# A change to a kernel

A Trainium2 kernel in raw Bass. Each change is traced through the code before it is run; then its result is given, and at the end why.

## The inputs

From the reference program:

~~~python
D_MODEL = 2048
BATCH = 1
SEQ = 256
DEPTH = 1
HG_HEADS = 8
HG_KDIM = 128
HG_VDIM = 128
HG_QF = HG_HEADS * HG_KDIM
HG_WIDTH = HG_HEADS * HG_VDIM
HG_CHUNK = 64
AT_HEADS = 16
AT_KV_HEADS = 2
AT_HEAD_DIM = 64
AT_GROUP = AT_HEADS // AT_KV_HEADS
AT_WIDTH = AT_HEADS * AT_HEAD_DIM
AT_KV_WIDTH = AT_KV_HEADS * AT_HEAD_DIM
WINDOW = 128
BLOCK = 128
D_FF = 4 * D_MODEL
EPS = 1e-6
SPLIT_SIZES = (HG_QF, HG_QF, HG_WIDTH, HG_WIDTH, AT_WIDTH, AT_KV_WIDTH, AT_KV_WIDTH, D_MODEL, D_MODEL)
D_IN = sum(SPLIT_SIZES)
N_DIFF_HEADS = 8
DIFF_QK_DIM = 64
DIFF_V_DIM = 2 * DIFF_QK_DIM
N_DSA_HEADS = 8
DSA_HEAD_DIM = 128
N_IDX_HEADS = 16
IDX_DIM = 64
INDEX_TOPK = 256
D_FF_2 = ((8 * D_MODEL // 3 + 255) // 256) * 256
ROPE_THETA = 500000.0
ROPE_FRACTION = 4
Q_BLOCK = 128
ADA_CHUNKS = 6
RMS_EPS = 1e-6
DIFF_Q = N_DIFF_HEADS * 2 * DIFF_QK_DIM
DIFF_K = N_DIFF_HEADS * 2 * DIFF_QK_DIM
DIFF_V = N_DIFF_HEADS * DIFF_V_DIM
DSA_Q = N_DSA_HEADS * DSA_HEAD_DIM
IDX_K = IDX_DIM
def setup_inputs(seed=0):
    out = dict(first_inputs(seed))
    for name, value in second_inputs(seed + 1).items():
        if name != "x":
            out[name + "_2"] = value
    return out
def setup_inputs(seed=0):
    import zlib
    import numpy as np
    out = dict(_drawn_inputs(seed))
    spreads = {}
    factors = {'q_norm': 3.48,
     'k_norm': 3.366,
     'sinks': 6.792,
     'g_attn_pre_2': 3.259,
     'g_attn_post_2': 4.676,
     'g_ffn_pre_2': 3.479,
     'g_ffn_post_2': 4.841,
     'lambda_q1_2': 64.0,
     'lambda_k1_2': 200.0,
     'lambda_q2_2': 4.103,
     'g_diff_sub_2': 5.543}
    for name, (base, spread) in spreads.items():
        noise = np.random.default_rng([zlib.crc32(name.encode()), seed]).standard_normal(out[name].shape)
        drawn = base * np.exp(spread * noise) if base else spread * noise
        out[name] = __import__('jax').numpy.asarray(drawn.astype(out[name].dtype))
    for name, factor in factors.items():
        out[name] = (out[name] * factor).astype(out[name].dtype)
    return out
~~~

## The kernel

This version passes the check below. Parts that the changes do not touch are left out, as marked.

~~~python
from contextlib import ExitStack
import numpy as np
import concourse.bass as bass
from concourse import mybir
F32 = mybir.dt.float32
F32R = mybir.dt.float32r
I32 = mybir.dt.int32
ACT = mybir.ActivationFunctionType
ALU = mybir.AluOpType
AX = mybir.AxisListType
P = 128
T = 256
D = 2048
ND = D // P
# ... lines 15 to 22 left out
Z_DQ, Z_DK, Z_DV, Z_SQ, Z_SK, Z_SV, Z_IQ, Z_IKW, Z_IK, Z_FF2 = 0, 8, 16, 24, 32, 33, 34, 42, 43, 32
C_NMIX, C_NFFN, C_GAPRE, C_GAPOST, C_GFPRE, C_GFPOST, C_C, C_LB, C_HG, C_GD, C_QN, C_KN = (
# ... lines 25 to 28 left out
class Layer:
    def __init__(self, before, steps, wide=None):
        self.panel = before.panel + sum(before.steps) if before else 0
        self.step = before.step + before.wide if before else 0
        self.steps = steps
        self.wide = len(steps) if wide is None else wide
L1 = Layer(None, [4] * 11, wide=9)
LG = Layer(L1, [4] * 8, wide=0)
# ... lines 37 to 44 stand in the diff
LF2 = Layer(L8B, ([4] * 12) * 2 + [4] * 6 + [3] * 4, wide=0)
N_PANELS = LF2.panel + sum(LF2.steps)
N_HALVES = 2 * N_PANELS
# ... lines 48 to 52 left out
ADA_FOLDS_AT = [2 * L4.panel + 2, 2 * LF1.panel + 2]
for c in range(4):
    up = LF1.panel + 32 * c
# ... lines 56 to 71 left out
PANEL_INC = 64
N_VECTORS = 14
N_SMALL = 10
def build(nc, x, norm_mix, w_in, lb_logits, hg_norm, q_norm, k_norm, sinks, w_hg_out, w_at_out,
# ... lines 76 to 84 left out
    with ctx:
        base = 16512
        def at(name, shape, dt, kb):
            return nc.alloc_sbuf_tensor_at(name, shape, dt, offset=base + int(kb * 1024))
# ... lines 89 to 91 left out
        hs = at("hs", [P, ND, 2 * T], F32R, 64)
# ... lines 93 to 102 left out
        te = at("te", [P, 4, T], F32, 172)
# ... lines 104 to 107 left out
        mix_rows = at("mix_rows", [P, 2, D], F32, 124)
        f_rows = at("f_rows", [P, 2, D], F32, 124)
        ff_rows = at("ff_rows", [P, 2, D], F32, 156)
# ... lines 111 to 117 left out
        ident = at("ident", [P, P], F32, 199)
# ... lines 119 to 128 left out
        dup = at("dup", [P, 2, P], F32, 202.5)
# ... lines 130 to 166 left out
        iw = sm_cols[:, 224:256].rearrange("p (b n) -> p b n", b=2)
# ... lines 168 to 182 left out
        mixed_rows = at("mixed_rows", [P, 2, 2, 512], F32, 104)
        pt1 = at("pt1", [P, 4, 3 * P], F32, 112)
        vt1 = at("vt1", [P, 2, P], F32, 118)
# ... lines 186 to 191 stand in the diff
        posi = at("posi", [P, T], I32, 180)
        ang = at("ang", [P, T], F32, 181)
        rnd = at("rnd", [P, T], F32, 182)
        red = at("red", [P, T], F32, 183)
        ps = ctx.enter_context(nc.psum_tensor("ps", [P, 8, 512], F32))
        sems = {}
        def sem(name):
            if name not in sems:
                sems[name] = ctx.enter_context(nc.semaphore(name))
            return sems[name]
        raw_loaded = [sem(f"raw_loaded{i}") for i in range(RAW_SLOTS)]
        wh_ready, wl_ready, half_used = sem("wh_ready"), sem("wl_ready"), sem("half_used")
        tile_done, half_copied, tile_summed = sem("tile_done"), sem("half_copied"), sem("tile_summed")
        ada_loaded = [sem(f"ada_loaded{i}") for i in range(4)]
        across_done, across_copied, across_summed = sem("across_done"), sem("across_copied"), sem("across_summed")
# ... lines 207 to 214 left out
        G_HG, G_AT = 5376, 5376 + D
        @block.sync
        def _(sp):
            slots = raw[:].rearrange("p s (k n) -> p s k n", k=KT_PANEL)
            def load(p, slot, parts):
                sp.wait_ge(wl_ready, 2 * p + 2)
                for n, (c0, width, src) in enumerate(parts):
                    inc = 16 if n < len(parts) - 1 else PANEL_INC - 16 * n
                    sp.dma_start(slots[:, slot, :, c0:c0 + width], src).then_inc(raw_loaded[slot], inc)
# ... lines 224 to 226 left out
            def small(dst, src, signal=small_loaded):
                loads[signal] += 1
                sp.dma_start(dst, src).then_inc(signal, 16)
# ... lines 230 to 271 left out
            for s in range(8):
                c0 = (G_HG, G_AT)[s % 2] + 512 * (s // 2)
# ... lines 274 to 297 left out
            for s in range(11):
                for k in range(4):
                    w = ks(win2, k)
                    c0 = {0: 4352, 1: 4864}.get(s, (3072, 3584, 0, 512, 1024, 1536, 2048, 2560)[s - 3])
# ... lines 302 to 338 left out
        FILL_MIX, FILL_MIXED, FILL_FFN, FILL_A, FILL_ATT, FILL_F = range(6)
# ... lines 340 to 369 left out
        def bank(t, n):
            return 4 * (t % 2) + n
        @block.tensor
        def _(pe):
            def step(p, dp, t, dt, tiles, rhs, panels=4, split=None, after={}, done=0):
                pe.wait_ge(tile_summed, 4 * (t + dt) + 4)
                last = len(tiles) - 1
                for h in range(done, 2 * panels):
                    slot = (2 * p + h) % WH_SLOTS
                    if split is not None:
                        pe.wait_ge(split[0], split[1] + 2 * h + 2)
                    pe.wait_ge(wl_ready, 2 * (p + dp) + h + 9)
                    for n, (c0, m) in enumerate(tiles):
                        b = bank(t, n)
                        for kk in range(2):
                            k = 2 * h + kk
                            w0 = 512 * kk + c0
                            nc.tensor.matmul(ps[0:m, b, :], wh[:, slot, w0:w0 + m], rhs(n, k), start=k == 0, stop=False)
                        for kk in range(2):
                            k = 2 * h + kk
                            w0 = 512 * kk + c0
                            mm = nc.tensor.matmul(ps[0:m, b, 0:T], wl[:, slot, w0:w0 + m], rhs(n, k)[:, 0:T],
                                                  start=False, stop=k == 4 * panels - 1)
                        if h == 2 * panels - 1 and n < last:
                            mm.then_inc(tile_done, 1 if n < last - 1 else 4 - last)
                    mm.then_inc(half_used, 1)
                    if h in after:
                        after[h]()
            def first_half():
                pe.wait_ge(tile_summed, 4)
                pe.wait_ge(sem("hs_lo"), 2)
                pe.wait_ge(wh_ready, 1)
                for n, (c0, m) in enumerate(FULL):
                    for k in range(2):
                        nc.tensor.matmul(ps[:, n, :], wh[:, 0, 512 * k + c0:512 * k + c0 + m], hs[:, k, :],
                                         start=k == 0, stop=False)
                pe.wait_ge(wl_ready, 9)
                for n, (c0, m) in enumerate(FULL):
                    for k in range(2):
# ... lines 409 to 415 stand in the diff
                        pe.wait_ge(split[0], split[1] + 2 * h + 2)
# ... lines 417 to 427 stand in the diff
                    if i:
                        mm.then_inc(half_used, 1)
                    elif h == last:
                        mm.then_inc(done, 1)
                for h in range(last + 1 - apart):
                    weights(h)
                    tokens(h, 0)
                    tokens(h, 1)
                    if h in after:
                        after[h]()
                for i in range(2):
                    for h in range(last + 1 - apart, last + 1):
                        if i == 0:
                            weights(h)
                        tokens(h, i)
            FULL = [(0, P), (P, P), (2 * P, P), (3 * P, P)]
            def from_hs(n, k):
# ... lines 445 to 514 left out
            def factors_of_x():
                pe.wait_ge(sem("row_diagonal"), 2)
                pe.wait_ge(tile_summed, 12)
# ... lines 518 to 538 left out
            nc.tensor.transpose(ps[:, 3, 0:ND], rows2[0:ND, :], ident[0:ND, 0:ND]).then_inc(sem("vectors_turned"), 1)
# ... lines 540 to 542 left out
            step(0, 0, 0, 0, FULL, from_hs, split=(sem("hs_lo"), 0), done=1,
                 after=dict([(h, first_turn_after(2 + h)) for h in range(1, 5)] + [(5, last_turns)]))
# ... lines 545 to 552 left out
            for d in range(2):
                pe.wait_ge(tile_summed, 20 + 4 * d)
                across(16 + 4 * d, 4, 4 * d, normed_part)
            for s in range(6, 10):
                if s < 8:
                    pe.wait_ge(sem("v_ready"), 2 * s - 10)
                step(4 * s, 0, s - 2, 0, FULL, from_hs)
            def query_sums():
                pe.wait_ge(tile_summed, 4 * 9 + 4)
# ... lines 562 to 580 left out
            def hg_states(h):
# ... lines 582 to 585 left out
                else:
                    pe.wait_ge(sem("v_ready"), 4)
# ... lines 588 to 606 left out
            def keys_double():
# ... lines 608 to 612 left out
                mm.then_inc(sem("keys_doubled"), 1)
            def values_turn():
# ... lines 615 to 617 left out
                mm.then_inc(sem("v_turned"), 1)
# ... lines 619 to 638 left out
            def swa_mix(u):
                g, heads = unit_heads(u)
                pe.wait_ge(sem("v_ready"), 5)
                pe.wait_ge(SWA["pt_ready"], 2 * (u + 1))
                v = vt1[:, :, 64 * (g // 2):64 * (g // 2) + 64]
                for part in range(3):
                    for j, m in enumerate(heads):
                        dst = ps[half(m), 6, (0, P, P)[part]:(P, T, T)[part]]
# ... lines 647 to 650 left out
            def heads_of_first(n):
# ... lines 652 to 668 left out
                if n == 25:
                    pe.wait_ge(sem("v_ready"), 5)
# ... lines 671 to 681 left out
            for s in range(8):
                if s < 2:
                    pe.wait_ge(tile_summed, 4 * LY.step + 4 + 4 * s)
                else:
                    pe.wait_ge(sem("gate_copied"), 2 * s - 2)
                across(LG.panel + 4 * s, 4, (2, 0)[s % 2], normed_part,
                       after={h: heads_of_first_after(8 * s + h) for h in range(8)})
# ... lines 689 to 716 left out
            for d in range(4):
                if d in (0, 2):
                    pe.wait_ge(sem("hs_lo"), ND * FILL_MIXED + (12, 16)[d // 2])
                across(L4.panel + 4 * d, 4, (4, 6, 0, 2)[d], mixed_part,
                       split=(sem("hs_lo"), ND * FILL_MIXED) if d == 0 else None,
                       after={2: out_turn_after(d - 1) if d else mixed_turn_after(3)})
            def ffn_chunk(c):
                t = LF1.step + 4 * c
                for s in range(4):
# ... lines 726 to 731 left out
                    step(LF1.panel + 4 * s, 32 * c, t + s, 0, FULL, from_hs,
                         split=(sem("hs_lo"), ND * FILL_FFN) if (c, s) == (0, 0) else None,
                         after={1: out_turn_after(3), 4: factors_across} if (c, s) == (0, 0) else {})
                pe.wait_ge(tile_summed, 4 * (t + 4) + 4)
                for d in range(4):
                    if d == 2:
                        pe.wait_ge(tile_summed, 4 * (t + 4) + 8)
                    across(LF1.panel + 32 * c + 16 + 4 * d, 4, (4, 6, 0, 2)[d], ff_part,
                           split=(sem("ff_lo"), 16 * c) if d == 0 else None, apart=4 if (c, d) == (3, 3) else 0)
            for c in range(4):
# ... lines 742 to 760 stand in the diff
                    for qt in range(2):
                        for i in (4 * f + 2 * j, 4 * f + 2 * j + 1):
                            mm = nc.tensor.matmul(ps[:, 4 + i % 4, QT[qt]],
                                                  z[half(i), Z_IQ + i // 2, qt * P:(qt + 1) * P],
                                                  z[half(i), Z_IK, 0:KEYS[qt]], start=True, stop=True)
# ... lines 766 to 791 left out
            def dsa_mix(u):
                pe.wait_ge(DSA["pt_ready"], 2 * (u + 1))
                for j in range(2):
                    mix(ps[:, 6, j * T:(j + 1) * T], vts, pt1[:, 2 * (u % 2) + j, :]).then_inc(DSA["mixed"], 1)
# ... lines 796 to 804 left out
            def diff_turn(u):
# ... lines 806 to 810 left out
                for i in range(3):
                    mm = nc.tensor.transpose(ps[:, 6, i * P:(i + 1) * P], smw1[:, u % 4, 0, i * P:(i + 1) * P],
                                             ident[:])
# ... lines 814 to 820 stand in the diff
            def heads_of_second(n):
                if n == 25:
                    index_prepare()
# ... lines 824 to 845 left out
                    pe.wait_ge(sem("spread_loaded"), 3)
                    pair_spreads(PN_DIFF, (5, 6, 7, 4))
            pe.wait_ge(across_summed, 36)
# ... lines 849 to 859 stand in the diff
                    for n, (c0, m) in enumerate(FULL):
                        if h == 0 and i:
                            pe.wait_ge(sem("proj_copied"), 4 * i - 3 + n)
                        for kk in range(2):
                            k = 2 * h + kk
                            w0 = 512 * kk + c0
                            sums = ps[:, n, 0:T]
                            nc.tensor.matmul(sums, wh[:, slot, w0:w0 + m], hs[:, k, 0:T], start=k == 0, stop=False)
                            nc.tensor.matmul(sums, wl[:, slot, w0:w0 + m], hs[:, k, 0:T], start=False, stop=False)
                            mm = nc.tensor.matmul(sums, wh[:, slot, w0:w0 + m], hs[:, k, T:2 * T], start=False,
# ... lines 870 to 872 left out
                    mm.then_inc(half_used, 1)
# ... lines 874 to 876 left out
            def values_part(k, c0):
                return hs[:, k, c0:c0 + P]
            def dsa_part(k, c0):
                return hs[:, k, c0:c0 + P]
            def diff_part(k, c0):
                return hs[:, 8 + k, c0:c0 + P]
            def heads_after(n):
                return lambda: heads_of_second(n)
            for d in range(2):
                pe.wait_ge(sem("proj_copied"), 22 + 2 * d)
                across(L7V.panel + 4 * d, 4, 2 * d, values_part,
                       after={h: heads_after(72 + 8 * d + h) for h in range(8)})
# ... lines 889 to 895 stand in the diff
                       after={h: heads_after(88 + 4 * s + h) for h in range(4)})
            for s in range(4):
                if s < 2:
# ... lines 899 to 901 left out
                across(L8B.panel + 2 * s, 2, 2 * s, diff_part,
                       split=(sem("hs_lo"), ND * FILL_ATT + 8) if s == 0 else None, apart=4 if s == 3 else 0)
# ... lines 904 to 920 left out
            for c in range(3):
                up = LF2.panel + 48 * c
                steps, panels = (8, 4) if c < 2 else (6, 3)
                for s in range(steps):
# ... lines 925 to 934 left out
                    after = {h: turn_after(1, 3 + h) for h in range(5)} if g == 0 else {}
                    if s:
                        after = {2: hidden_turn_after(c, g - 1, 2 * s - 2)}
                    across(up + 4 * s, 4, 2 * (g % 2), normed_part,
                           split=(sem("hs_lo"), ND * FILL_F) if g == 0 else None, after=after, done=sem("gate_done"))
                last = 8 * c + steps - 1
                for d in range(4):
# ... lines 942 to 945 left out
                    across(up + 4 * steps + panels * d, panels, 2 * d, ff_part,
                           split=(ff2_lo, 16 * c) if d == 0 else None, apart=4 if (c, d) == (2, 3) else 0,
                           after={2: hidden_turn_after(c, last, 2 * steps - 2)} if d == 0 else {})
# ... lines 949 to 954 left out
        def _(act):
            def feed(h, dp):
# ... lines 957 to 963 left out
                act.wait_ge(half_used, h + 2 * dp + 1)
# ... lines 965 to 989 left out
            def copy_halves(t, dt, p_end, dp, widths=(P, P, P, P)):
                last = len(widths) - 1
                for n, m in enumerate(widths):
                    if n < last:
                        act.wait_ge(tile_done, 3 * (t + dt) + n + 1)
                    else:
                        act.wait_ge(half_used, 2 * (p_end + dp) + 4)
                    act.wait_ge(tile_summed, 4 * (t + dt) + n + 5)
                    nc.scalar.activation(te[0:m, n, :], ps[0:m, bank(t, n), T:2 * T], ACT.Copy
                                         ).then_inc(half_copied, 1 if n < 3 and n < last else 4 - n)
# ... lines 1000 to 1030 left out
            def hs_high(f, j):
                for k in (2 * j, 2 * j + 1):
                    act.wait_ge(sem("hs_value"), ND * f + k + 1)
                    nc.scalar.activation(hs[:, k, 0:T], ts[:, k % 4, :], ACT.Copy).then_inc(sem("hs_hi"), 1)
            def rows_out(a, p_end, b, dst, d):
                for r in range(2):
                    if r == 0:
                        act.wait_ge(across_done, a + 1)
                    else:
                        act.wait_ge(half_used, 2 * p_end + 4)
                    nc.scalar.activation(dst[:, r, 512 * d:512 * d + 512], ps[:, b + r, :], ACT.Copy
                                         ).then_inc(across_copied, 1)
            def pair_squares(ns):
                for n in ns:
                    if n >= 2:
                        act.wait_ge(sem("pair_summed"), n - 1)
                    t0 = pair_norms[n][0]
                    nc.scalar.activation(psq[:, n % 2, :, :], z[:, t0:t0 + 2, :], ACT.Square
                                         ).then_inc(sem("pair_squared"), 1)
            def pair_roots(ns, b):
# ... lines 1051 to 1053 left out
                nc.scalar.activation(rstd[0:64, 1, :], ps[0:64, b, 0:T], ACT.Sqrt, bias=eps[0:64, :],
                                     scale=1.0 / 64).then_inc(sem("set_rooted"), 1)
# ... lines 1056 to 1060 left out
            nc.scalar.activation(cols[:, 0:ND], ps[:, 3, 0:ND], ACT.Copy).then_inc(sem("cols_ready"), 1)
            def x_square(t):
# ... lines 1063 to 1066 left out
                if t:
                    act.wait_ge(sem("x_squared"), 2)
                    nc.scalar.activation(x_root, x_sum, ACT.Sqrt, bias=eps, scale=1.0 / D).then_inc(sem("x_rooted"), 1)
            def first_high(j):
                act.wait_ge(sem("xn_turned"), j + 1)
                for a in range(2):
                    k = 2 * j + a
                    nc.scalar.activation(hs[:, k, 0:T], ps[:, 4 + j % 4, a * T:(a + 1) * T], ACT.Copy,
                                         scale=cols[:, C_NMIX + k:C_NMIX + k + 1]).then_inc(sem("hs_hi"), 1)
# ... lines 1076 to 1122 left out
            def hg_values(d):
                for i in range(2):
# ... lines 1125 to 1128 left out
                    nc.scalar.activation(z[:, Z_HI + 4 * d:Z_HI + 4 * d + 4, i * P:(i + 1) * P],
                                         ps[:, 4 * d + i, :].rearrange("p (h c) -> p h c", h=4), ACT.Copy,
                                         scale=x_root[:, i:i + 1]).then_inc(sem("v_ready"), 1)
# ... lines 1132 to 1146 left out
            for s in range(6, 11):
                for h in range(8):
# ... lines 1149 to 1166 left out
                    if (s, h) == (10, 1):
                        act.wait_ge(tile_summed, 4 * 7 + 12)
# ... lines 1169 to 1179 left out
            def keys_out(t0, n, count, b):
                act.wait_ge(sem("keys_doubled"), count)
                nc.scalar.activation(z[:, t0:t0 + n, :], ps[:, b, 0:n * T].rearrange("p (a t) -> p a t", a=n),
                                     ACT.Copy).then_inc(sem("keys_ready"), 1)
            def hg_token(h):
# ... lines 1185 to 1187 left out
                nc.scalar.activation(tok[:, h % 2, :, :], ps[:, 4, 0:T].rearrange("p (a c) -> p a c", a=2),
                                     ACT.Copy).then_inc(sem("hg_tok"), 1)
# ... lines 1190 to 1207 left out
            def swa_high(u):
                act.wait_ge(sem("ohg_lo"), 8)
                act.wait_ge(SWA["mixed"], 2 * (u + 1))
                nc.scalar.activation(oat[:, u, 0:T], ps[:, 6, 0:T], ACT.Copy).then_inc(SWA["out_hi"], 1)
            def heads_of_first(n):
                if n % 2 == 0 and 0 <= (n - 2) // 2 < 8:
                    hg_token((n - 2) // 2)
                if n == 20:
                    keys_out(Z_AK, 2, 1, 4)
                    act.wait_ge(sem("keys_ready"), 1)
# ... lines 1218 to 1225 left out
                if n == 24:
                    act.wait_ge(sem("v_turned"), 1)
                    nc.scalar.activation(vt1[:], ps[:, 7, 0:2 * P].rearrange("p (a c) -> p a c", a=2), ACT.Copy
                                         ).then_inc(sem("v_ready"), 1)
                if n == 28:
                    for h in range(8):
                        act.wait_ge(sem("hg_gated"), h // 2 + 1)
                        nc.scalar.activation(ohg[:, h, 0:T], z[:, Z_HI + h, :], ACT.Copy).then_inc(sem("ohg_hi"), 1)
# ... lines 1234 to 1239 left out
            def gates_out(s):
                if s:
                    act.wait_ge(sem("gate_stored"), 16 * s)
                for i in range(2):
                    if i == 0:
                        act.wait_ge(across_done, s + 3)
                    else:
                        act.wait_ge(half_used, 2 * (LG.panel + 4 * s) + 12)
# ... lines 1248 to 1334 left out
            act.dma_start(mask[:], k_causal).then_inc(sem("masks_loaded"), 16)
            def rope_roll(r):
                t0, n, w = ropes[r]
# ... lines 1338 to 1347 stand in the diff
                    act.wait_ge(sem("rope_sin"), r - 3)
                rows = roll_rows(w)
                for i, (to, frm, count) in enumerate(rows):
                    act.dma_start(rolled[to:to + count, r % 4, 0:n, :], z[frm:frm + count, t0:t0 + n, :]
# ... lines 1352 to 1377 left out
            def diff_pt(u):
# ... lines 1379 to 1382 left out
                nc.scalar.activation(pt1[:, u % 2, :], ps[:, 6, 0:3 * P], ACT.Copy).then_inc(DIFF["pt_ready"], 1)
            def diff_high(u):
                act.wait_ge(DIFF["mixed"], u + 1)
                nc.scalar.activation(z[:, Z_DV + u, :], ps[:, 7, 0:T], ACT.Copy).then_inc(DIFF["out_hi"], 1)
            def attention_high(tiles):
                for j in tiles:
                    src = z[:, (Z_SQ if j < 8 else Z_DV - 8) + j, :]
# ... lines 1390 to 1401 stand in the diff
                    rope_roll(ROLL_AT[n])
                if 33 <= n < 49 and (n - 33) % 4 < 2:
                    first = (n - 33) // 4 * 4 + (n - 33) % 4 * 2
# ... lines 1405 to 1410 left out
                if n == 88:
                    act.wait_ge(sem("row_spilled"), 16)
                    act.wait_ge(sem("hs_lo"), ND * FILL_ATT + 8)
                    act.dma_start(ga_row[:], row_spill[0:1, :].to_broadcast([P, D])).then_inc(sem("row_loaded"), 16)
# ... lines 1415 to 1420 left out
                if 81 <= n < 85:
                    act.wait_ge(DSA["out_hi"], 4)
                    act.wait_ge(half_used, 2 * (L7V.panel + 4) + n - 81 + 5)
# ... lines 1424 to 1427 left out
                if n == 90:
                    act.wait_ge(sem("spread_in"), 48)
                    nc.scalar.activation(spread[:], spread_in2[:], ACT.Copy).then_inc(sem("spread_loaded"), 1)
# ... lines 1431 to 1443 left out
                if n == 98:
                    pair_roots(PN_DIFF, 4)
                if n == 100:
# ... lines 1447 to 1457 stand in the diff
                        act.wait_ge(sem("proj_done"), 3 * i + n + 1)
                    else:
                        act.wait_ge(half_used, 2 * (L7N.panel + 4 * i + 4) + 4)
                    nc.scalar.activation(z[:, narrow_tile(i, n), :], ps[:, n, 0:T], ACT.Copy
                                         ).then_inc(sem("proj_copied"), 1)
            for i in range(6):
                p = L7N.panel + 4 * i
                for h in range(8):
                    if h == 7:
                        narrow_out(i)
                    feed(2 * p + h + 4, 0)
                    heads_of_second(2 * (p - L7.panel) + h)
            def values_out(d):
# ... lines 1471 to 1477 stand in the diff
                                         ps[:, 2 * d + i, :].rearrange("p (h c) -> p h c", h=4), ACT.Copy
                                         ).then_inc(sem("v_ready"), 1)
            for d in range(2):
                p = L7V.panel + 4 * d
                for h in range(8):
# ... lines 1483 to 1485 left out
                    heads_of_second(2 * (p - L7.panel) + h)
            for s in range(4):
                p = L8A.panel + 2 * s
                for h in range(4):
                    feed(2 * p + h + 4, 0)
# ... lines 1491 to 1497 stand in the diff
                    feed(2 * p + h + 4, 0)
                    if s and h == 1:
                        row_squares(R_MIXED, mix_rows, s - 1, across_summed, 38 + 2 * s)
            last = 8 * R_MIXED
            row_squares(R_MIXED, mix_rows, 2, across_summed, 44)
            row_square(last + 6, R_MIXED, mix_rows, 3, 0, across_summed, 47)
            row_roots(R_MIXED, 4, FIRST)
            feed(2 * LF2.panel, 0)
# ... lines 1506 to 1523 left out
            def gated(p, g, u):
# ... lines 1525 to 1530 left out
                for i in range(2):
                    if i == 0:
                        act.wait_ge(sem("gate_done"), g + 1)
                    else:
                        act.wait_ge(half_used, 2 * p + 12)
# ... lines 1536 to 1539 left out
            for c in range(2):
                for s in range(8):
                    gated(LF2.panel + 48 * c + 4 * s, 8 * c + s, 2 * s)
                for d in range(4):
                    p = LF2.panel + 48 * c + 32 + 4 * d
                    for h in range(8):
# ... lines 1546 to 1550 left out
                            act.dma_start(row_spill[1].rearrange("(j p) -> p j", p=P), gf, allow_slow_non_contiguous=True
                                          ).then_inc(sem("row_spilled"), 16)
                        if (c, d, h) == (1, 3, 0):
                            act.wait_ge(sem("row_spilled"), 32)
# ... lines 1555 to 1561 stand in the diff
                p = LF2.panel + 120 + 3 * d
                for h in range(6):
                    feed(2 * p + h + 4, 0)
# ... lines 1565 to 1567 left out
                    if d and h == 1:
                        row_squares(R_FF, ff_rows, d - 1, across_summed, 54 + 2 * d)
            row_square(8 * R_FF + 6, R_FF, ff_rows, 3, 0, across_summed, 63)
# ... lines 1571 to 1578 left out
        def _(dve):
# ... lines 1580 to 1609 left out
            def ada_fold(chunk):
# ... lines 1611 to 1614 left out
                nc.vector.tensor_reduce(ada_part[:].rearrange("p i j -> p j i"),
                                        ada_turned[:].rearrange("p (j i c) -> p j i c", i=4, c=32), AX.X, ALU.add
                                        ).then_inc(ada_folded, 1)
            def ada_close(chunk):
                dve.wait_ge(ada_back, 64 * (chunk + 1))
# ... lines 1620 to 1629 stand in the diff
                    nc.vector.tensor_tensor(dst, ps[:, bank(t, n), 0:T], te[:, n, :], ALU.add).then_inc(sem("dve_part"), 1)
                for n, dst in enumerate(tiles):
                    dve.wait_ge(sem("dve_part"), 4 * t + n + 1)
                    nc.vector.tensor_tensor(dst, dst, rstd[:, 0, :], ALU.mult
                                            ).then_inc(tile_summed, 1 if n < len(tiles) - 1 else 4 - n)
            def sums_of_x(tiles):
                for n, dst in enumerate(tiles):
                    total(0, 0, n, dst)
            def scale_first(tiles):
                dve.wait_ge(sem("rooted"), 1)
                dve.wait_ge(tile_summed, 12)
                for n, dst in enumerate(tiles):
                    nc.vector.tensor_tensor(dst, dst, rstd[:, 0, :], ALU.mult).then_inc(sem("dve_part"), 1)
            def summed(t, dt, n):
                dve.wait_ge(tile_summed, 4 * (t + dt) + n + 9)
# ... lines 1645 to 1667 left out
            def row_add(a, p_end, b, dst, src, d, r):
                if r == 0:
                    dve.wait_ge(across_done, a + 1)
                else:
                    dve.wait_ge(half_used, 2 * p_end + 4)
                c = slice(512 * d, 512 * d + 512)
                nc.vector.tensor_tensor(dst[:, r, c], src[:, r, c], ps[:, b + r, :], ALU.add).then_inc(across_summed, 1)
            def rows_add(a, p_end, b, dst, src, d):
                for r in range(2):
                    row_add(a, p_end, b, dst, src, d, r)
# ... lines 1678 to 1681 left out
            def rows_reduce(i, squares, tokens=slice(0, 2)):
                dve.wait_ge(sem("row_squared"), squares)
                nc.vector.tensor_reduce(row_sum[i][:, tokens], row_sq[i].rearrange("p (r d) -> p r d", r=2)[:, tokens, :],
                                        AX.X, ALU.add).then_inc(sem("row_reduced"), 1)
# ... lines 1686 to 1689 left out
            FILLS = [(R_A, x_rows, a_rows, a1, mod[:, 0:ND], FILL_A), (R_F, x_back, f_rows, a2, mod[:, 48:48 + ND], FILL_F)]
            def rows_normed(f, q, r):
                i, src, dst, _, _, _ = FILLS[f]
# ... lines 1693 to 1730 left out
            def pair_scale(ns, banks, part=None):
                for i, n in enumerate(ns):
                    if part is not None and n not in part:
                        continue
                    t0, _, _, gain = pair_norms[n]
# ... lines 1736 to 1744 left out
            nc.vector.memset(m8[:, 0, 2:4], 0.0).then_inc(half_used, WH_SLOTS)
            nc.vector.memset(m8[:, 0, 4:6], 0.0).then_inc(tile_summed, 8)
# ... lines 1747 to 2092 left out
            def rope_parts(r):
                t0, n, w = ropes[r]
# ... lines 2095 to 2103 left out
            def rope_add(r):
                t0, n, _ = ropes[r]
                dve.wait_ge(sem("rope_cos"), r + 1)
                nc.vector.tensor_tensor(z[:, t0:t0 + n, :], z[:, t0:t0 + n, :], ts[:, 2 * (r % 2):2 * (r % 2) + n, :],
                                        ALU.add).then_inc(sem("rope_done"), 1)
            def index_add(i):
                dve.wait_ge(sem("idx_relu"), i + 1)
                for qt in range(2):
                    if i:
                        dve.wait_ge(sem("idx_added"), 2 * i + qt - 1)
                    nc.vector.scalar_tensor_tensor(out=sc[:, QT[qt]], in0=rl[:, i % 4, QT[qt]],
                                                   scalar=iw[:, qt, i:i + 1], in1=sc[:, QT[qt]],
                                                   op0=ALU.mult, op1=ALU.add).then_inc(sem("idx_added"), 1)
# ... lines 2117 to 2136 left out
            def mask_and_max(v, u, scale, add):
                b = u % 4
                for j in range(2):
                    dve.wait_ge(v["scored"], 2 * u + j + 1)
                    nc.vector.scalar_tensor_tensor(out=smw1[:, b, j, :], in0=ps[:, 4 + j, 0:SC], scalar=scale,
                                                   in1=add[:], op0=ALU.mult, op1=ALU.add).then_inc(v["masked"], 1)
# ... lines 2143 to 2164 left out
            def diff_weigh(u):
# ... lines 2166 to 2173 left out
                for qt in range(2):
                    p1, p2 = smw1[:, b, 0, QT[qt]], smw1[:, b, 1, QT[qt]]
                    dve.wait_ge(DIFF["weighted"], 4 * u + qt + 1)
                    nc.vector.scalar_tensor_tensor(out=p1, in0=p1, scalar=rs4[:, b, qt:qt + 1], in1=p2,
                                                   op0=ALU.mult, op1=ALU.add).then_inc(DIFF["weighted"], 1)
# ... lines 2179 to 2184 left out
            def heads_of_second(n):
# ... lines 2186 to 2193 left out
                if n == 32:
                    modulate(a2, 64, C_GFPRE, 1.0)
                    modulate(ga, 32, C_GAPOST, 0.0)
# ... lines 2197 to 2203 stand in the diff
                    pick(n - 50)
                if n == 58:
                    select()
# ... lines 2207 to 2221 left out
            for s in range(3):
                for h in range(8):
                    feed(2 * (L7.panel + 4 * s) + h + 4, 0)
                    heads_of_second(8 * s + h)
                if s == 0:
                    dve.wait_ge(sem("xt_spilled"), 64)
# ... lines 2228 to 2236 stand in the diff
            def mixed_gain(d, r, count):
                rows_gain(mix_rows, ga_row, d, r, count)
            def mixed_into_x(r):
                for d in range(4):
                    c = slice(512 * d, 512 * d + 512)
                    dve.wait_ge(sem("row_gained"), 2 * d + r + 1)
                    nc.vector.scalar_tensor_tensor(out=x_back[:, r, c], in0=mix_rows[:, r, c],
                                                   scalar=row_root[R_MIXED][:, r:r + 1], in1=x_back[:, r, c],
                                                   op0=ALU.mult, op1=ALU.add).then_inc(sem("row_updated"), 1)
            last = 8 * R_MIXED
            for s in range(3):
                p = L8B.panel + 2 * s
                for h in range(4):
                    feed(2 * p + h + 4, 0)
                    if s and h == 2:
                        if s == 1:
                            dve.wait_ge(sem("row_loaded"), 16)
# ... lines 2254 to 2270 stand in the diff
            rows_invert(R_MIXED, 5, OTHERS)
            rows_reduce(R_F, last + 11, FIRST)
            mixed_into_x(1)
# ... lines 2274 to 2298 left out
            for c in range(2):
                for s in range(8):
                    gated(LF2.panel + 48 * c + 4 * s, 8 * c + s, 2 * s)
                for d in range(4):
                    p = LF2.panel + 48 * c + 32 + 4 * d
                    for h in range(8):
# ... lines 2305 to 2307 left out
                        if (c, d, h) == (1, 1, 0):
                            dve.wait_ge(ada_read, 12)
                            modulate(gf, 80, C_GFPOST, 0.0)
# ... lines 2311 to 2317 stand in the diff
                for d in range(4):
                    c = slice(512 * d, 512 * d + 512)
                    dve.wait_ge(sem("row_gained"), 8 + 2 * d + r + 1)
                    nc.vector.scalar_tensor_tensor(out=x_back[:, r, c], in0=ff_rows[:, r, c],
                                                   scalar=row_root[R_FF][:, r:r + 1], in1=x_back[:, r, c],
                                                   op0=ALU.mult, op1=ALU.add).then_inc(sem("row_updated"), 1)
            last = 8 * R_FF
            for d in range(4):
                p = LF2.panel + 120 + 3 * d
                for h in range(6):
# ... lines 2328 to 2330 left out
                    if d and h == 2:
                        if d == 1:
                            dve.wait_ge(sem("row_loaded"), 32)
# ... lines 2334 to 2346 stand in the diff
            ff_into_x(1)
    return nc
def constants():
# ... lines 2350 to 2353 left out
    for w, width in enumerate((64, 128)):
        n = width // 4
# ... lines 2356 to 2396 left out
~~~

## The check

Each version is built for the chip and then run in the instruction-level simulator with its race detector on. The run must end, and the outputs must be finite and agree with the reference within bounds. A version can fail by a data race, a semaphore race, a deadlock, NaN or inf, wrong values, a read of memory that it has not written, or a refusal by the build. The simulator fills memory that was never written with NaN and refuses most reads of bytes that still belong to an earlier tile.

## Change 1, to the kernel above

~~~diff
--- before.py
+++ after.py
@@ -37,8 +37,9 @@
 LY = Layer(LG, [4] * 4, wide=0)
 L4 = Layer(LY, [4] * 4, wide=0)
 LF1 = Layer(L4, [4] * 32, wide=16)
-L7 = Layer(LF1, [4] * 3)
-L7N = Layer(L7, [4] * 6, wide=0)
+L7 = Layer(LF1, [4] * 2)
+L7S = Layer(L7, [4], wide=0)
+L7N = Layer(L7S, [4] * 6, wide=0)
 L7V = Layer(L7N, [4] * 2, wide=0)
 L8A = Layer(L7V, [2] * 4, wide=0)
 L8B = Layer(L8A, [2] * 4, wide=0)
@@ -186,6 +187,7 @@
         vtd = at("vtd", [P, 2, 8, P], F32, 172)
         vts = at("vts", [P, 2, P], F32, 121)
         rl = at("rl", [P, 4, SC], F32, 112)
+        short_rows = at("short_rows", [P, 2, T], F32, 108)
         sc = at("sc", [P, SC], F32, 118)
         selm = at("selm", [P, SC], F32, 119.5)
         rolled = at("rolled", [P, 4, 2, T], F32, 184)
@@ -409,7 +411,7 @@
                         mm = nc.tensor.matmul(ps[:, n, 0:T], wl[:, 0, 512 * k + c0:512 * k + c0 + m], hs[:, k, 0:T],
                                               start=False, stop=False)
                 mm.then_inc(half_used, 1)
-            def across(p, panels, b, lhs, split=None, after={}, apart=0, done=across_done):
+            def across(p, panels, b, lhs, split=None, after={}, apart=0, done=across_done, width=512):
                 last = 2 * panels - 1
                 def weights(h):
                     if split is not None:
@@ -417,11 +419,11 @@
                     pe.wait_ge(wl_ready, 2 * p + h + 9)
                 def tokens(h, i):
                     slot = (2 * p + h) % WH_SLOTS
-                    sums = ps[:, b + i, :]
+                    sums = ps[:, b + i, 0:width]
                     for kk in range(2):
                         k = 2 * h + kk
                         hi, lo = lhs(k, i * P), lhs(k, T + i * P)
-                        w = slice(512 * kk, 512 * kk + 512)
+                        w = slice(512 * kk, 512 * kk + width)
                         nc.tensor.matmul(sums, hi, wh[:, slot, w], start=k == 0, stop=False)
                         nc.tensor.matmul(sums, hi, wl[:, slot, w], start=False, stop=False)
                         mm = nc.tensor.matmul(sums, lo, wh[:, slot, w], start=False, stop=k == 2 * last + 1)
@@ -742,19 +744,16 @@
                 ffn_chunk(c)
             rows_turns(0)
             def index_prepare():
-                pe.wait_ge(tile_summed, 4 * L8B.step + 8)
-                nc.tensor.matmul(ps[:, 7, 0:T], dup[0:64, 0, :], z[0:64, Z_IKW, :], start=True, stop=True
-                                 ).then_inc(sem("keys_doubled"), 1)
-                for kt in range(2):
-                    nc.tensor.transpose(ps[:, 6, kt * P:(kt + 1) * P], z[:, Z_SV, kt * P:(kt + 1) * P], ident[:])
-                    mm = nc.tensor.transpose(ps[:, 6, 2 * P + 16 * kt:2 * P + 16 * kt + 16],
-                                             z[64:80, Z_IKW, kt * P:(kt + 1) * P], ident[64:80, 64:80])
-                mm.then_inc(sem("v_turned"), 1)
+                pe.wait_ge(sem("v_ready"), 13)
+                for a in range(2):
+                    for i in range(2):
+                        mm = nc.tensor.transpose(ps[:, 7, a * T + i * P:a * T + (i + 1) * P],
+                                                 short_rows[:, i, a * P:(a + 1) * P], ident[:])
+                mm.then_inc(sem("keys_doubled"), 1)
             def index_scores(f):
                 if f == 0:
                     pe.wait_ge(sem("rope_done"), 6)
-                    pe.wait_ge(sem("v_ready"), 7)
-                    pe.wait_ge(sem("keys_ready"), 2)
+                    pe.wait_ge(sem("keys_ready"), 3)
                 else:
                     pe.wait_ge(sem("idx_relu"), 4 * f)
                 for j in range(2):
@@ -814,7 +813,7 @@
                 mm.then_inc(DIFF["turned"], 1)
             def diff_mix(u):
                 pe.wait_ge(DIFF["pt_ready"], u + 1)
-                pe.wait_ge(sem("v_ready"), 9 if u < 4 else 11)
+                pe.wait_ge(sem("v_ready"), 15 if u < 4 else 17)
                 if u:
                     pe.wait_ge(DIFF["out_hi"], u)
                 mix(ps[:, 7, 0:T], vtd[:, :, u, :], pt1[:, u % 2, :]).then_inc(DIFF["mixed"], 1)
@@ -849,11 +848,14 @@
             step(L7.panel, 0, L7.step, 0, FULL, from_hs, split=(sem("hs_lo"), ND * FILL_A),
                  after={h: turn_after(0, 3 + h) for h in range(5)})
             step(L7.panel + 4, 0, L7.step + 1, 0, FULL, from_hs)
-            step(L7.panel + 8, 0, L7.step + 2, 0, FULL[:2] + [(2 * P, 80)], from_hs)
+            pe.wait_ge(tile_summed, 4 * L7.step + 12)
+            def short_part(k, c0):
+                return hs[:, k, c0:c0 + P]
+            across(L7S.panel, 4, bank(L7.step, 0), short_part, width=336)
             def narrow_step(i):
                 p = L7N.panel + 4 * i
                 if i == 0:
-                    pe.wait_ge(tile_summed, 4 * L8B.step + 4)
+                    pe.wait_ge(tile_summed, 4 * L8B.step + 8)
                 for h in range(8):
                     slot = (2 * p + h) % WH_SLOTS
                     pe.wait_ge(wl_ready, 2 * p + h + 9)
@@ -889,7 +891,7 @@
             pe.wait_ge(sem("hs_lo"), ND * FILL_ATT + 8)
             for s in range(4):
                 if s < 2:
-                    pe.wait_ge(sem("v_ready"), 9 + 2 * s)
+                    pe.wait_ge(sem("v_ready"), 15 + 2 * s)
                 else:
                     pe.wait_ge(across_copied, 2 * s - 2)
                 across(L8A.panel + 2 * s, 2, 2 * (s % 2), dsa_part,
@@ -1338,10 +1340,8 @@
                 act.wait_ge(sem("rolled_clear"), 1)
                 if r < 4:
                     act.wait_ge(tile_summed, 4 * (L7.step + r // 2) + 12)
-                elif r == 4:
-                    act.wait_ge(tile_summed, 4 * L8B.step + 8)
-                elif r == 5:
-                    act.wait_ge(sem("keys_ready"), 2)
+                elif r < 6:
+                    act.wait_ge(sem("keys_ready"), r - 2)
                 else:
                     act.wait_ge(sem("proj_copied"), 2 * (r - 5))
                 if r >= 4:
@@ -1390,12 +1390,10 @@
                     nc.scalar.activation(hs[:, j, 0:T], src, ACT.Copy).then_inc(sem("hs_hi"), 1)
             def heads_of_second(n):
                 if n == 25:
-                    keys_out(Z_IK, 1, 2, 7)
-                    act.wait_ge(sem("v_turned"), 2)
-                    nc.scalar.activation(vts[:], ps[:, 6, 0:2 * P].rearrange("p (a c) -> p a c", a=2), ACT.Copy
-                                         ).then_inc(sem("v_ready"), 1)
-                    nc.scalar.activation(iw, ps[:, 6, 2 * P:2 * P + 32].rearrange("p (a c) -> p a c", a=2), ACT.Copy,
-                                         scale=1.0 / 32).then_inc(sem("v_ready"), 1)
+                    act.wait_ge(sem("keys_doubled"), 2)
+                    for a, t0 in enumerate((Z_SK, Z_IK)):
+                        nc.scalar.activation(z[:, t0, :], ps[:, 7, a * T:(a + 1) * T], ACT.Copy
+                                             ).then_inc(sem("keys_ready"), 1)
                 if n < 5:
                     hs_high(0, 3 + n)
                 if n in ROLL_AT:
@@ -1447,11 +1445,28 @@
                     for j in range(4):
                         act.wait_ge(sem("pair_normed"), 10 + j)
                         attention_high((8 + 2 * j, 9 + 2 * j))
+            def short_out():
+                for i in range(2):
+                    if i == 0:
+                        act.wait_ge(across_done, 39)
+                    else:
+                        act.wait_ge(half_used, 2 * (L7S.panel + 4) + 4)
+                    sums = ps[:, bank(L7.step, 0) + i, :]
+                    nc.scalar.activation(short_rows[:, i, 0:P], sums[:, 0:P], ACT.Copy).then_inc(sem("v_ready"), 1)
+                    nc.scalar.activation(short_rows[:, i, P:T].rearrange("p (a c) -> p a c", a=2),
+                                         sums[:, T:T + 64].unsqueeze(1).to_broadcast([P, 2, 64]), ACT.Copy
+                                         ).then_inc(sem("v_ready"), 1)
+                    nc.scalar.activation(vts[:, i, :], sums[:, P:T], ACT.Copy).then_inc(sem("v_ready"), 1)
+                    nc.scalar.activation(iw[:, i, :], sums[:, T + 64:T + 80], ACT.Copy, scale=1.0 / 32
+                                         ).then_inc(sem("v_ready"), 1)
             for s in range(3):
                 for h in range(8):
                     feed(2 * (L7.panel + 4 * s) + h + 4, 0)
                     heads_of_second(8 * s + h)
-                copy_halves(L7.step + s, 0, L7.panel + 4 * s + 4, 0, widths=(P,) * 4 if s < 2 else (P, P, 80))
+                if s < 2:
+                    copy_halves(L7.step + s, 0, L7.panel + 4 * s + 4, 0)
+                else:
+                    short_out()
             def narrow_out(i):
                 for n in range(4):
                     if n < 3:
@@ -1471,7 +1486,7 @@
                 act.wait_ge(sem("rope_done"), 18)
                 for i in range(2):
                     if i == 0:
-                        act.wait_ge(across_done, 39 + d)
+                        act.wait_ge(across_done, 40 + d)
                     else:
                         act.wait_ge(half_used, 2 * (L7V.panel + 4 * d) + 12)
                     nc.scalar.activation(vtd[:, i, 4 * d:4 * d + 4, :],
@@ -1491,7 +1506,7 @@
                     heads_of_second(2 * (p - L7.panel) + h)
                 if s == 0:
                     act.wait_ge(DIFF["scored"], 16)
-                rows_out(40 + s, p + 2, 2 * (s % 2), mix_rows, s)
+                rows_out(41 + s, p + 2, 2 * (s % 2), mix_rows, s)
             for s in range(4):
                 p = L8B.panel + 2 * s
                 for h in range(4 if s < 3 else 0):
@@ -1555,7 +1570,7 @@
                             act.dma_start(gf_row[:], row_spill[1:2, :].to_broadcast([P, D])
                                           ).then_inc(sem("row_loaded"), 16)
                     if c == 0:
-                        rows_out(48 + d, p + 4, 2 * d, ff_rows, d)
+                        rows_out(49 + d, p + 4, 2 * d, ff_rows, d)
             for s in range(6):
                 gated(LF2.panel + 96 + 4 * s, 16 + s, 2 * s)
             for d in range(4):
@@ -1620,10 +1635,9 @@
                 sums = mod[:, 8 * chunk:8 * chunk + 8]
                 link(nc.vector.tensor_reduce(sums, ada_quarters[:].rearrange("p r j -> p j r"), AX.X, ALU.add))
                 nc.vector.tensor_tensor(sums, sums, bada[:, 8 * chunk:8 * chunk + 8], ALU.add).then_inc(ada_read, 1)
-            def total(t, dt, n, dst, m=P, inc=1):
+            def total(t, dt, n, dst):
                 dve.wait_ge(half_copied, 4 * (t + dt) + n + 1)
-                nc.vector.tensor_tensor(dst, ps[0:m, bank(t, n), 0:T], te[0:m, n, :], ALU.add
-                                        ).then_inc(tile_summed, inc)
+                nc.vector.tensor_tensor(dst, ps[:, bank(t, n), 0:T], te[:, n, :], ALU.add).then_inc(tile_summed, 1)
             def totals_of_x(t, tiles):
                 for n, dst in enumerate(tiles):
                     dve.wait_ge(half_copied, 4 * t + n + 1)
@@ -2197,7 +2211,7 @@
                     nc.vector.memset(row_sum[R_MIXED], 0.0).then_inc(sem("gain_ready"), 1)
                     dve.wait_ge(sem("masks_loaded"), 64)
                     link(nc.vector.tensor_copy(sc[:], mask[:]))
-                    dve.wait_ge(sem("v_ready"), 7)
+                    dve.wait_ge(sem("v_ready"), 13)
                 if 34 <= n < 50:
                     index_add(n - 34)
                 if 50 <= n < 58:
@@ -2228,9 +2242,6 @@
                 if s < 2:
                     for n in range(4):
                         total(L7.step + s, 0, n, z[:, Z_IQ + 4 * s + n, :])
-                else:
-                    for n, (t0, m) in enumerate(((Z_SK, P), (Z_SV, P), (Z_IKW, 80))):
-                        total(L7.step + s, 0, n, z[0:m, t0, :], m=m, inc=2 if m < P else 1)
             for n in range(24, 104):
                 feed(2 * L7.panel + n + 4, 0)
                 heads_of_second(n)
@@ -2254,17 +2265,17 @@
                         for r in range(2):
                             mixed_gain(s - 1, r, last + 2 * s - 1 + r)
                 dve.wait_ge(across_copied, 2 * s + 2)
-                rows_add(44 + s, p + 2, 2 * s, mix_rows, mix_rows, s)
+                rows_add(45 + s, p + 2, 2 * s, mix_rows, mix_rows, s)
             for r in range(2):
                 mixed_gain(2, r, last + 5 + r)
             dve.wait_ge(across_copied, 8)
-            row_add(47, LF2.panel, 6, mix_rows, mix_rows, 3, 0)
+            row_add(48, LF2.panel, 6, mix_rows, mix_rows, 3, 0)
             rows_reduce(R_MIXED, last + 7, FIRST)
             mixed_gain(3, 0, last + 7)
             rows_invert(R_MIXED, 4, FIRST)
             dve.wait_ge(sem("xt_reloaded"), 32)
             mixed_into_x(0)
-            row_add(47, LF2.panel, 6, mix_rows, mix_rows, 3, 1)
+            row_add(48, LF2.panel, 6, mix_rows, mix_rows, 3, 1)
             feed(2 * LF2.panel, 0)
             rows_reduce(R_MIXED, last + 12, OTHERS)
             mixed_gain(3, 1, last + 12)
@@ -2311,7 +2322,7 @@
                             nc.vector.memset(row_sum[R_FF], 0.0).then_inc(sem("gain_ready"), 1)
                     if c:
                         dve.wait_ge(across_copied, 8 + 2 * d + 2)
-                        rows_add(52 + d, p + 4, 2 * d, ff_rows, ff_rows, d)
+                        rows_add(53 + d, p + 4, 2 * d, ff_rows, ff_rows, d)
             for s in range(6):
                 gated(LF2.panel + 96 + 4 * s, 16 + s, 2 * s)
             def ff_into_x(r):
@@ -2334,13 +2345,13 @@
                         for r in range(2):
                             rows_gain(ff_rows, gf_row, d - 1, r, last + 2 * d - 1 + r)
                 if d < 3:
-                    rows_add(56 + d, p + 3, 2 * d, ff_rows, ff_rows, d)
-            row_add(59, N_PANELS, 6, ff_rows, ff_rows, 3, 0)
+                    rows_add(57 + d, p + 3, 2 * d, ff_rows, ff_rows, d)
+            row_add(60, N_PANELS, 6, ff_rows, ff_rows, 3, 0)
             rows_reduce(R_FF, last + 7, FIRST)
             rows_gain(ff_rows, gf_row, 3, 0, last + 7)
             rows_invert(R_FF, 8, FIRST)
             ff_into_x(0)
-            row_add(59, N_PANELS, 6, ff_rows, ff_rows, 3, 1)
+            row_add(60, N_PANELS, 6, ff_rows, ff_rows, 3, 1)
             rows_reduce(R_FF, last + 8, OTHERS)
             rows_gain(ff_rows, gf_row, 3, 1, last + 8)
             rows_invert(R_FF, 9, OTHERS)
~~~

### Trace

1. The diff, hunk by hunk.
 - Layers: `L7` drops to two steps, and `L7S` has one four-panel step with `wide=0`.
 - Buffers: `short_rows` is 2 KiB at 108.
 - PE `across`: gains `width`.
 - PE `index_prepare`, `index_scores`, `diff_mix`: transposes into bank 7; new `v_ready` and `keys_ready` counts.
 - PE main: the short step becomes `across` on banks from `bank(L7.step, 0)`; `narrow_step` and the L8A wait change.
 - ACT: `rope_roll` waits, the n == 25 block, `short_out`, and `across_done` numbers raised by one.
 - DVE: `total` is simplified, `v_ready` becomes 13, the s == 2 totals go, and the `across_done` indices rise by one.

2. Layer numbers. `L1.wide` is 9, LG, LY and L4 add 0, and LF1 starts at step 9 with 16 wide, so `L7.step` is 25. L7S.step is 27 and L8B.step is 27 (28 before). Panels are unchanged: L7S.panel = L7.panel + 8 and L7N.panel = L7.panel + 12. `tile_summed` starts at 8 and gains 4 per step, so after steps 25 and 26 it is 8 + 4·27 = 116. `4 * L8B.step + 8` is also 116, so that expression still means that all wide steps are summed.

3. Does the short `across` overwrite live banks? `bank(25, 0)` is 4, so it uses banks 4 and 5. Step 25 used banks 4 to 7. The added wait is `4 * 25 + 12` = 112 = 8 + 4·26, meaning step 25 is totalled. Step 26 occupies banks 0 to 3. `narrow_step(0)` writes banks 0 to 3 after 116, when step 26 has been totalled; its former 4·28 + 4 was also 116. The banks are free each time.

4. Operands of that `across`. For h = 0, k is 0 and 1; for h = 7, k is 14 and 15. `short_part(k, T + i * P)` reads the low part in columns 256 to 511 of `hs`. The weight slice is 0:336 or 512:848, within a half of 1024 columns. The output is 336 fp32 = 1344 bytes, within one 2 KiB bank. The three products hi·wh, hi·wl and lo·wh are the same as in `step`, and the default width keeps other callers unchanged. The removed total did not multiply by `rstd`, so no scale is lost. Former tiles 0, 128 and 256 (80 wide) were keys, values and index key plus weights, giving columns 0:128, 128:256, 256:320 and 320:336.

5. Completion of the short step. Row tile 0 increments `across_done` at h = 7. Values formerly waited for 39 + d, so the new product is number 39 and values become 40 and 41. Rows out of L8A use a + 1 = 42 + s. L8B `rows_add` waits for 46 + s, its last piece for 49; LF2's `49 + d`, `53 + d`, `57 + d` and 60 continue the series. Row tile 1 is guarded by `half_used` at `2 * (L7S.panel + 4) + 4`, the same form as `copy_halves` with its end panel. `apart` is 0, so the h = 7, i = 1 product carries the final increment. The Trainium skill's TensorE page says MATMULs complete in program order, so a last-product increment covers its predecessors.

6. `short_out` writes, per i: keys to `short_rows[:, i, 0:P]`; columns 256:320 broadcast over a = 2 into 128 columns; values to `vts[:, i, :]`; and 320:336 scaled by 1/32 into `iw[:, i, :]`, sixteen columns. Source and destination shapes are [P,128], [P,2,64], [P,128] and [P,16]. ScalarE reads PSUM and writes SBUF legally. Every byte of `short_rows` is written before use. ACT reads bank 4 while PE may write bank 5, which are different banks.

7. `v_ready` values. `hg_values` gives 4 and `vt1` gives 5. Eight increments give 13. `values_out` gives 15 after d = 0 and 17 after d = 1. `diff_mix` waits for 15 or 17, L8A for 15 and 17, and DVE for 13. All come from ACT in sequence, so no other engine's increment can fill a count. The numbers agree.

8. `index_prepare`. Token tile i and block a go from `short_rows[:, i, a*P:(a+1)*P]` to bank 7 columns a·256 + i·128, so the ends are 0 and 384:512. Each output has 128 feature partitions and 128 tokens. Block 1 holds the index key twice, matching the former `dup` product over both halves. Is bank 7 still live from step 25? `v_ready` 13 follows from `across_done`, which follows from the wait for 112. The removed `tile_summed` wait is covered for bank 7.

9. ACT at n = 25 waits for `keys_doubled` 2; `keys_double` gave 1 and this gives 2. The two copies raise `keys_ready` from 1 to 2 and 3, writing Z_SK and Z_IK. `rope_roll(4)` waits for 2 and `rope_roll(5)` for 3. Is there a cycle if roll 4 stands at n = 24? ACT would then wait for its own later copy. Roll 5 already needed the n = 25 copy, and the block stands before the ROLL_AT test, so n of 25 or more is safe. The ROLL_AT table is left out; this point stays open.

10. PE at `index_scores(0)`: `keys_ready` 3 means both reads of bank 7 are finished, and `v_ready` 13 was already met, so banks 4 and 5 are drained. Later banks `4 + i % 4` are free. `dsa_mix` reads `vts`, and PE passed 13 earlier. `index_add` reads `iw` after the DVE wait at n = 32.

11. DVE's total no longer writes Z_SK; ACT's copy does. Does `rope_parts(4)` see it? Its waits are left out. Tile r = 5 was already written by ACT in the passing code and goes through the same loop body; an in-place cosine product must follow the DMA that reads the tile, and that DMA is issued after the `keys_ready` wait. `rope_add` waits on `rope_cos` and is ordered behind that.

12. Memory at 108 to 110 KiB. `rl` begins at 112 and `vts` lies at 121 to 122. `mixed_rows` covers 104 to 112, but its readers on PE come before L4, and ACT writes only after PE's product 39. Whether an omitted buffer is live there in L7 is not shown. `vts` and `iw` are written somewhat earlier than before, still behind the same product. No printed reader conflicts.

13. Progress. ACT feeds up to half h + 4 before `short_out`, four halves past the short step, so PE has all eight halves; DVE feeds the same and then moves on without waiting. PE then reaches n = 24 and 25 while ACT finishes `short_out` on PE work already queued. PE's wait for 13 depends only on ACT, and ACT's n = 25 wait only on PE. The `total` calls shown pass four arguments. `te` is reused only after the totals of step 26.

14. Weighing. No fault appears in the printed lines. The riskiest new access is PE's read of `short_rows` and its write of bank 7, closed by `pe.wait_ge(sem("v_ready"), 13)`. What remains is the unprinted roll schedule and the memory map. The forecast is that the version passes.

Verdict before the run: it passes the check (chance of passing: 83 in 100).

### Result

The version passed the check. It also gave the right result on a Trainium2 chip.

## Why change 1 passed

A near version failed with a data race:

~~~text
PsumBankConflict: PSUM bank conflict (core 0): Activation READ(ps) and the earlier PE WRITE(ps) both use PSUM bank 7, partitions 0-31, and nothing orders them: the earlier instruction is PE instruction #7216 and engine Activation is only synchronized with PE instructions through #7214.
Prior Instruction I-9160 :  PE Matmult out=[dt.float32@ps_set+3968:[[4096, 128], [1, 128]]] in=[dt.float32@ident_78_set:[[128, 128], [1, 128]], dt.float32@short_rows_120_set+384:[[512, 128], [1, 128]]] start_tensor_calc=True stop_tensor_calc=True is_transpose=True tile_size=(128, 128) tile_position=(0, 0)  update:S[keys_doubled]++1
[cut]
~~~

From that version to this one:

~~~diff
--- before.py
+++ after.py
@@ -750,5 +750,5 @@
                         mm = nc.tensor.transpose(ps[:, 7, a * T + i * P:a * T + (i + 1) * P],
                                                  short_rows[:, i, a * P:(a + 1) * P], ident[:])
-                    mm.then_inc(sem("keys_doubled"), 1)
+                mm.then_inc(sem("keys_doubled"), 1)
             def index_scores(f):
                 if f == 0:
@@ -1391,6 +1391,6 @@
             def heads_of_second(n):
                 if n == 25:
+                    act.wait_ge(sem("keys_doubled"), 2)
                     for a, t0 in enumerate((Z_SK, Z_IK)):
-                        act.wait_ge(sem("keys_doubled"), a + 2)
                         nc.scalar.activation(z[:, t0, :], ps[:, 7, a * T:(a + 1) * T], ACT.Copy
                                              ).then_inc(sem("keys_ready"), 1)
~~~

The likeliest place to break was the hand-over of bank 7 from PE to ACT at n = 25. `index_prepare` puts four transposes into that one bank: block a = 0 in columns 0 to 255, block a = 1 in columns 256 to 511. ACT then copies each block out.

In this version `mm.then_inc(sem("keys_doubled"), 1)` stands after both loops, so only the fourth transpose raises the count from 1 to 2. ACT runs `act.wait_ge(sem("keys_doubled"), 2)` before either copy, so both reads follow every write.

The near version raised the count after each block and waited for `a + 2`. ACT could read block 0 once the count was 2, while PE wrote block 1. The message names the PE write at `ps` offset 3968 = 7·512 + 256 + 128, which is a = 1, i = 1, with input `short_rows` offset 384. ACT was ordered only through #7214, the write is #7216. #7214 is likely the last transpose of block 0, and the read likely the a = 0 copy; the message does not print it.

The columns are disjoint, but the deciding rule is per bank. It comes from the message, and the Trainium skill's PSUM page agrees: two engines on one bank and quadrant at once raise `PSUM_COLLISION`, even at disjoint columns. The near version on a chip: not run.

The trace in hindsight. The forecast was right. Step 9 states the wait that decides it, `keys_doubled` 2 before both copies, but does not say that the two blocks share bank 7, nor that an increment per block would let ACT read during PE's writes. Step 14 names PE's write of bank 7 and `v_ready` 13 as the riskiest place; that wait protects the inputs and the bank's earlier use, not the read by ACT.

One clause is not borne out: step 12 says that the readers of `mixed_rows` on PE come before L4, but `mixed_turn_after(3)`, likely such a reader, stands inside the first product of L4. That is still before product 39, so the step's conclusion holds. Steps 9, 11 and 12 leaned on left-out lines: `ROLL_AT`, the waits in `rope_parts`, and the readers of `mixed_rows`. The pass settles for the simulator that roll 4 causes no deadlock and that no race was reported at those places.

To carry over. When a change has one engine fill a PSUM bank in parts and another read it in parts, and the writer does not wait for each read before it writes the next part, check that the reader's first wait covers the last write into that bank and quadrant, not only the write of its own columns.
